# A change to a kernel

A Trainium2 kernel in raw Bass. Each change is traced through the code before it is run; then its result is given, and at the end why.

## The inputs

From the reference program:

~~~python
D_MODEL = 2048
BATCH = 1
SEQ = 256
DEPTH = 2
N_MIXERS = 2
N_S5 = (DEPTH + 1) // 2
N_DSA = DEPTH // 2
S5_GROUP = 16
S5_GROUPS = D_MODEL // S5_GROUP
S5_STATE = 64
DT_MIN = 0.001
DT_MAX = 0.1
N_HEADS = 16
HEAD_DIM = D_MODEL // N_HEADS
IDX_HEADS = 16
IDX_DIM = 64
TOPK_MAX = 256
Q_BLOCK = 128
ROPE_THETA = 10000.0
DSA_IN = 3 * D_MODEL + IDX_HEADS * IDX_DIM + IDX_HEADS + IDX_DIM
D_FF = ((8 * D_MODEL // 3 + 255) // 256) * 256
ALPHA = (2.0 * DEPTH) ** 0.25
BETA = (8.0 * DEPTH) ** -0.25
LN_EPS = 1e-5
kernel_name = "hybrid_s5_dsa_deepnorm_adaln"
_drawn_inputs = setup_inputs
def setup_inputs(seed: int = 0) -> dict:
    key = jax.random.key(seed)
    ks = jax.random.split(key, 24)
    f32 = jnp.float32
    D = D_MODEL
    def nrm(k, shape, scale):
        return jax.random.normal(k, shape, f32) * scale
    x = nrm(ks[0], (BATCH, SEQ, D), 1.0)
    c = nrm(ks[1], (BATCH, D), 1.0)
    positions = (jax.random.randint(ks[2], (BATCH, 1), 0, 4096) + jnp.arange(SEQ)[None, :]).astype(jnp.int32)
    ada_w = nrm(ks[3], (DEPTH, D, 6 * D), 0.1 * D ** -0.5)
    ada_b = nrm(ks[4], (DEPTH, 6 * D), 0.01)
    ln_g = 1.0 + nrm(ks[5], (DEPTH, 2, D), 0.02)
    ln_b = nrm(ks[6], (DEPTH, 2, D), 0.02)
    s5_in_w = nrm(ks[7], (N_S5, D, D), D ** -0.5)
    n_idx = jnp.arange(S5_STATE, dtype=f32)
    s5_a_re = -0.5 * jnp.exp(nrm(ks[8], (N_S5, S5_GROUPS, S5_STATE), 0.05))
    s5_a_im = math.pi * n_idx + nrm(ks[9], (N_S5, S5_GROUPS, S5_STATE), 0.05)
    s5_log_dt = jax.random.uniform(ks[10], (N_S5, S5_GROUPS), f32, math.log(DT_MIN), math.log(DT_MAX))
    s5_b_re = nrm(ks[11], (N_S5, S5_GROUPS, S5_STATE, S5_GROUP), (2 * S5_GROUP) ** -0.5)
    s5_b_im = nrm(ks[12], (N_S5, S5_GROUPS, S5_STATE, S5_GROUP), (2 * S5_GROUP) ** -0.5)
    s5_c_re = nrm(ks[13], (N_S5, S5_GROUPS, S5_GROUP, S5_STATE), S5_STATE ** -0.5)
    s5_c_im = nrm(ks[14], (N_S5, S5_GROUPS, S5_GROUP, S5_STATE), S5_STATE ** -0.5)
    s5_d = nrm(ks[15], (N_S5, D), 1.0)
    s5_glu_w = nrm(ks[16], (N_S5, D, 2 * D), D ** -0.5)
    s5_glu_w = s5_glu_w.at[:, :, :D].multiply(BETA)
    s5_glu_b = nrm(ks[17], (N_S5, 2 * D), 0.01)
    dsa_in_w = nrm(ks[18], (N_DSA, D, DSA_IN), D ** -0.5)
    dsa_out_w = nrm(ks[19], (N_DSA, D, D), BETA * D ** -0.5)
    ffn_w_in = nrm(ks[20], (DEPTH, D, 2 * D_FF), D ** -0.5)
    ffn_w_out = nrm(ks[21], (DEPTH, D_FF, D), BETA * D_FF ** -0.5)
    return {"x": x, "c": c, "positions": positions, "ada_w": ada_w, "ada_b": ada_b,
            "ln_g": ln_g, "ln_b": ln_b, "s5_in_w": s5_in_w, "s5_a_re": s5_a_re, "s5_a_im": s5_a_im,
            "s5_log_dt": s5_log_dt, "s5_b_re": s5_b_re, "s5_b_im": s5_b_im, "s5_c_re": s5_c_re,
            "s5_c_im": s5_c_im, "s5_d": s5_d, "s5_glu_w": s5_glu_w, "s5_glu_b": s5_glu_b,
            "dsa_in_w": dsa_in_w, "dsa_out_w": dsa_out_w, "ffn_w_in": ffn_w_in, "ffn_w_out": ffn_w_out}
def setup_inputs(seed=0):
    import zlib
    import numpy as np
    out = dict(_drawn_inputs(seed))
    spreads = {}
    factors = {'ada_b': 4.95,
     's5_a_re': 64.0,
     's5_a_im': 36.584,
     's5_log_dt': 37.856,
     's5_b_re': 48.496,
     's5_b_im': 51.208,
     's5_c_re': 49.584,
     's5_c_im': 49.576,
     's5_glu_b': 8.0}
    for name, (base, spread) in spreads.items():
        noise = np.random.default_rng([zlib.crc32(name.encode()), seed]).standard_normal(out[name].shape)
        drawn = base * np.exp(spread * noise) if base else spread * noise
        out[name] = __import__('jax').numpy.asarray(drawn.astype(out[name].dtype))
    for name, factor in factors.items():
        out[name] = (out[name] * factor).astype(out[name].dtype)
    return out
~~~

## The kernel

This version passes the check below. Parts that the changes do not touch are left out, as marked.

~~~python
from contextlib import ExitStack
import numpy as np
import concourse.bass as bass
from concourse import mybir
F32 = mybir.dt.float32
F32R = mybir.dt.float32r
I32 = mybir.dt.int32
ALU = mybir.AluOpType
ACT = mybir.ActivationFunctionType
AXX = mybir.AxisListType.X
ds = bass.ds
P = 128
SEQ = 256
TOK = SEQ // P
D = 2048
# ... lines 16 to 29 left out
NB = 512
UK = 2
RING = 4
CW = 1024
HALVES = D // CW
AW = 512
AU = D // P
VUNITS = HALVES * AU
FRONT = 2 * VUNITS
# ... lines 39 to 45 stand in the diff
          (6 * G, 1, 5 * D, 1, None)]
CHUNKS = SEQ // 2
HALF = CHUNKS // 2
LEAD = 16
PAIRS = GROUPS // 2
TWO_PI = 6.283185307179586
C1 = 6.28125
C2 = float(np.float32(int((TWO_PI - C1) * 2 ** 21) / 2 ** 21))
C3 = float(np.float32(TWO_PI - C1 - C2))
# ... lines 55 to 60 left out
    for at, dim in ((0, HD), (HD // 2, IDX_DIM)):
# ... lines 62 to 68 left out
def build(nc, x, c, positions, ada_w, ada_b, ln_g, ln_b, s5_in_w, s5_a_re, s5_a_im, s5_log_dt, s5_b_re, s5_b_im,
          s5_c_re, s5_c_im, s5_d, s5_glu_w, s5_glu_b, dsa_in_w, dsa_out_w, ffn_w_in, ffn_w_out, consts, out):
    ctx = ExitStack()
    with ctx:
        K = 1024
# ... lines 74 to 78 left out
        for name, size in (("xz", 16 * K), ("aT_hi", 16 * K), ("aT_lo", 16 * K), ("w_raw", 16 * K), ("w_hi", 16 * K),
                           ("w_lo", 16 * K), ("hT_hi", 16 * K), ("hT_lo", 16 * K), ("growA", 8 * K), ("growB", 8 * K),
                           ("ada_raw", 16 * K), ("ada_acc", 4 * K), ("brow", 4 * K), ("lnrow", 8 * K), ("stgA", 4 * K),
                           ("stgB", 4 * K), ("uT", 16 * K), ("ident", 512), ("ones", 512), ("parT", 512),
                           ("sin", 768), ("cos", 768), ("modcol", 768), ("phase", 3 * K), ("small", 768)):
            region(name, size)
        base = (nc.sbuf_base + 31) // 32 * 32
        ctx.enter_context(nc.sbuf_tensor("slab", [P, top[0] // 4], F32))
        def at(name, where, shape, dtype=F32, plus=0):
            return nc.alloc_sbuf_tensor_at(name, shape, dtype, offset=base + MAP[where] + plus)
# ... lines 89 to 92 left out
        aT_lo = at("aT_lo", "aT_lo", [P, KT, SEQ], F32R)
        w_raw = at("w_raw", "w_raw", [P, RING, UK, NB])
        w_hi = at("w_hi", "w_hi", [P, RING, UK, NB], F32R)
        w_lo = at("w_lo", "w_lo", [P, RING, UK, NB], F32R)
        w_hi_more = at("w_hi_more", "uT", [P, RING, UK, NB], F32R)
        w_lo_more = at("w_lo_more", "ada_raw", [P, RING, UK, NB], F32R)
        last_row = at("last_row", "hT_hi", [P, 4, 2, NB])
        grow = at("grow", "growA", [P, 2 * D])
        ada_raw = at("ada_raw", "ada_raw", [P, ARING, AW])
# ... lines 102 to 107 stand in the diff
        lnrow = at("lnrow", "lnrow", [P, 2, 2, NB])
        glub = at("glub", "lnrow", [P, 2, NB])
        stg = [at("stgA", "stgA", [P, TOK, NB]), at("stgB", "stgB", [P, TOK, NB])]
        ident = at("ident", "ident", [P, P])
        ones = at("ones", "ones", [P, P])
        parT = at("parT", "parT", [P, P])
        sin_t = at("sin_t", "sin", [P, 192])
        cos_t = at("cos_t", "cos", [P, 192])
        modcol = at("modcol", "modcol", [P, 4 * DEPTH * KT])
        csil = at("csil", "small", [P, KT])
        dcol = at("dcol", "small", [P, KT], plus=64)
        scol = at("scol", "small", [P, KT], plus=128)
        bcol = at("bcol", "small", [P, KT], plus=192)
        stats = at("stats", "small", [P, TOK, 4, 6], plus=256)
        mv = at("mv", "small", [P, TOK, 2], plus=448)
        rstd = at("rstd", "small", [P, TOK, 2], plus=480)
        wic = at("wic", "small", [P, TOK, IDX_HEADS], plus=512)
        soft = at("soft", "small", [P, 4, 4], plus=640)
        uT = at("uT", "uT", [P, KT, SEQ])
        st = at("st", "w_hi", [P, CHUNKS, 2, 4, 2, 8])
        Btab = [[at(f"B{d}_{ri}_tab", w, [P, KT, P], plus=ri * 8 * K) for ri in range(2)] for d, w in ((0, "aT_hi"), (1, "aT_lo"))]
        Ctab = [[at(f"C{d}_{ri}_tab", "growB", [P, KT, P], plus=(2 * d + ri) * 8 * K) for ri in range(2)] for d in range(2)]
        K0 = at("K0", "lnrow", [P, KT, P])
        prod = at("prod", "phase", [P, 2, 2, 4, 2, 8])
        tmp = at("tmp", "phase", [P, 2, 4, 2, 8], plus=1024)
        square = at("square", "phase", [P, 3, PAIRS])
        lam1 = at("lam1", "phase", [P, 2, PAIRS], plus=1536)
        lam4 = at("lam4", "phase", [P, 2, 2, 4, 2, 8], plus=2048)
        Bnat = [at("Bnat_re", "w_hi", [P, STATE, GSIZE]), at("Bnat_im", "w_hi", [P, STATE, GSIZE], plus=4 * K)]
        Cnat = [at("Cnat_re", "w_hi", [P, KT, STATE], plus=8 * K), at("Cnat_im", "w_hi", [P, KT, STATE], plus=12 * K)]
        Bbar = [at("Bbar_re", "w_lo", [P, GSIZE, 2, STATE]), at("Bbar_im", "w_lo", [P, GSIZE, 2, STATE], plus=8 * K)]
        Btmp = [at("Btmp0", "aT_hi", [P, STATE, GSIZE]), at("Btmp1", "aT_hi", [P, STATE, GSIZE], plus=4 * K)]
        Bdiag = [at("Bdiag_re", "hT_hi", [P, PAIRS, 2, GSIZE]), at("Bdiag_im", "hT_hi", [P, PAIRS, 2, GSIZE], plus=8 * K)]
        Cmask = [at("Cmask_re", "hT_lo", [P, KT, 2, STATE]), at("Cmask_im", "hT_lo", [P, KT, 2, STATE], plus=8 * K)]
        BLdiag = [at("BLdiag_re", "w_lo", [P, PAIRS, 2, GSIZE]), at("BLdiag_im", "w_lo", [P, PAIRS, 2, GSIZE], plus=8 * K)]
        wide_tmp = [at("wide_tmp0", "w_hi", [P, PAIRS, 2 * GSIZE]), at("wide_tmp1", "w_hi", [P, PAIRS, 2 * GSIZE], plus=8 * K)]
        scratch = [0]
        def pre(name, shape, dtype=F32):
            t = at(name, "uT", shape, dtype, plus=scratch[0])
# ... lines 147 to 157 left out
        staged = [at(f"staged{n}", "uT", [P, 4, SEQ], plus=scratch[0] + n * 4 * K) for n in range(2)]
# ... lines 159 to 177 left out
        assert scratch[0] <= 16 * K
# ... lines 179 to 181 left out
        kiT = at("kiT", "phase", [P, SEQ], plus=2048)
# ... lines 183 to 185 left out
        score = at("score", "hT_hi", [P, 2, SEQ], plus=2 * K)
        relu = at("relu", "hT_hi", [P, 2, SEQ], plus=4 * K)
        off = at("off", "hT_hi", [P, TOK, SEQ], plus=6 * K)
        best = at("best", "hT_hi", [P, 8], plus=8 * K)
        logit = at("logit", "stgA", [P, 2, SEQ])
        prob = at("prob", "stgA", [P, 2, SEQ], plus=2 * K)
        probT = at("probT", "stgB", [P, 2, SEQ])
        PS = [ctx.enter_context(nc.psum_tensor("psA", [P, TOK, NB], F32)),
              ctx.enter_context(nc.psum_tensor("psB", [P, TOK, NB], F32))]
        T = ctx.enter_context(nc.psum_tensor("psT", [P, 2, NB], F32))
        M = ctx.enter_context(nc.psum_tensor("psM", [P, 2, NB], F32))
        def sem(name):
            return ctx.enter_context(nc.semaphore(name))
        w_landed = [sem(f"w_landed{n}") for n in range(RING)]
        w_hi_ready, w_lo_ready, w_used = sem("w_hi_ready"), sem("w_lo_ready"), sem("w_used")
# ... lines 201 to 207 stand in the diff
        T_full, T_hi, T_free = sem("T_full"), sem("T_hi"), sem("T_free")
        rope_ready, rows_landed, row_used = sem("rope_ready"), [sem("rows_landed0"), sem("rows_landed1")], sem("row_used")
        glub_landed, sigmoid_done = sem("glub_landed"), sem("sigmoid_done")
        xn_ready, scale_ready, h_hi, h_ready = sem("xn_ready"), sem("scale_ready"), sem("h_hi"), sem("h_ready")
        var_ready, std_ready = sem("var_ready"), sem("std_ready")
        gained, half_full, last_landed = sem("gained"), sem("half_full"), sem("last_landed")
        dve = sem("dve")
        const_ready, constants = sem("const_ready"), sem("constants")
        x_landed, in_landed, b_landed, cm_landed = sem("x_landed"), sem("in_landed"), sem("b_landed"), sem("cm_landed")
        pe_prep, act_prep, dve_prep = sem("pe_prep"), sem("act_prep"), sem("dve_prep")
        bu_full, bu_read_act, bu_read_dve = sem("bu_full"), sem("bu_read_act"), sem("bu_read_dve")
        rec, y_full, y_read, gelu_done, g_hi, s5_done = (
            sem("rec"), sem("y_full"), sem("y_read"), sem("gelu_done"), sem("g_hi"), sem("s5_done"))
        gbias_landed, gate_ready, gate_full, gate_done = sem("gbias_landed"), sem("gate_ready"), sem("gate_full"), sem("gate_done")
        idx_full, idx_relu, idx_read, sel_ready = sem("idx_full"), sem("idx_relu"), sem("idx_read"), sem("sel_ready")
        lg_full, lg_ready, exp_done, p_ready, pT_full, pT_ready, o_full, o_hi, o_ready = (
            sem("lg_full"), sem("lg_ready"), sem("exp_done"), sem("p_ready"), sem("pT_full"), sem("pT_ready"),
            sem("o_full"), sem("o_hi"), sem("o_ready"))
        out_ready, out_landed = sem("out_ready"), sem("out_landed")
# ... lines 227 to 237 left out
        glu = Run("glu", 4, s5_glu_w[0], (D, 0), ada=[(0, 3, 0)], before="s5")
        runs = [s5_in, glu]
# ... lines 240 to 258 left out
        unit = turn = hs = aT_parts = norms = 0
        roped = 1
        use = [0, 0]
        for r in runs:
# ... lines 263 to 269 left out
            r.unit, r.turn, r.use, r.roped, r.aT0 = unit, turn, list(use), roped, aT_parts
            unit += r.per * r.n
# ... lines 272 to 278 left out
        UNITS, TURNS, NORMS = unit, turn, norms
        AHEAD = RING - 1
        def splits_last(r):
            return r is runs[-1] or runs[runs.index(r) + 1].before == "ln"
        def split(r, i, s):
            return (s == 1 and i == r.n - 1 and splits_last(r)) or (s == 0 and i == 0 and r.before == "ln")
        def next_of(r):
            return None if r is runs[-1] else runs[runs.index(r) + 1]
# ... lines 287 to 294 left out
        def high(u):
            return w_hi[:, slots[u]] if slots[u] < RING else w_hi_more[:, slots[u] - RING]
        def low(u):
            return w_lo[:, slots[u]] if slots[u] < RING else w_lo_more[:, slots[u] - RING]
# ... lines 299 to 303 left out
        def filled_to(r):
            return r.unit + r.n * r.per if r is s5_in or splits_last(r) else UNITS
# ... lines 306 to 309 left out
        def not_gates(q):
            return sum(streamed(k)[3] is None for k in range(q))
        def ada_at(n, per):
            return [k for k in range(AU) if 1 + k * (per - 5) // AU == n]
        def col_place(a):
            if a < FRONT:
                half, n = divmod(a, VUNITS)
                return n % 2, n // 2, half
            v, n = divmod(a, VUNITS)
            k, half = divmod(n, HALVES)
            return v, k, half
# ... lines 321 to 331 stand in the diff
        def glu_after(n):
            return max(a for a in range(COLS) if col_slots[a] == n) + 1
        def input_bank(n, g):
            return (T, M)[g // 2][:, g % 2] if n % 2 else PS[g // 2][:, g % 2]
        def inputs_read(n):
            return (2 * n, 2 * n) if n <= 4 else (8 + 4 * (n - 4), 8)
        def rec_after(half, c):
            n = c - 1 + LEAD * half
            if n < LEAD:
                return 3 * n + 3
            if n < CHUNKS - 1:
                return 3 * LEAD + 6 * (n - LEAD) + 5 + half
            return 3 * LEAD + 6 * (CHUNKS - 1 - LEAD) + 3 * (n - CHUNKS + 2)
# ... lines 345 to 353 left out
        def closes(r):
            return r is runs[-1] or bool(runs[runs.index(r) + 1].before)
        def product(r, i, s):
            if r is s5_in and i + s == 0:
                return r.unit + crossed.index((r.units - 1, 0)) + 1
            return r.unit + i * r.per + (s + 1) * r.units
# ... lines 360 to 363 left out
        def _(sp):
            sp.dma_start(cst[:], consts).then_inc(in_landed, 16)
            sp.dma_start(cdn[0:KT], c.rearrange("b (t p) -> (b t) p", p=P)).then_inc(in_landed, 16)
            sp.dma_start(cdn[KT:2 * KT], s5_d.rearrange("b (t p) -> (b t) p", p=P)).then_inc(in_landed, 16)
            sp.dma_start(parn[0:64], ln_g.rearrange("i j (t p) -> (i j t) p", p=P)).then_inc(in_landed, 16)
            sp.dma_start(parn[64:128], ln_b.rearrange("i j (t p) -> (i j t) p", p=P)).then_inc(in_landed, 16)
            sp.dma_start(a_re[:], s5_a_re[0]).then_inc(in_landed, 16)
            sp.dma_start(a_im[:], s5_a_im[0]).then_inc(in_landed, 16)
            sp.dma_start(ldt[:], s5_log_dt[0].rearrange("(g o) -> g o", o=1)).then_inc(in_landed, 16)
            for row, c0 in ((0, 0), (32, 3 * D)):
                for layer in range(DEPTH):
                    sp.dma_start(biasn[64 * layer + row:64 * layer + row + 32],
                                 ada_b[layer, c0:c0 + 2 * D].rearrange("(a p) -> a p", p=P)).then_inc(bias_landed, 16)
            sp.dma_start(pos_i[:], positions.rearrange("b (a p) -> p (b a)", p=P), allow_slow_non_contiguous=True).then_inc(in_landed, 16)
            def ada_unit(q, k):
                chunk0, layer, c0, _, _ = streamed(q)
                u = q * AU + k
                if u >= ARING:
                    sp.wait_ge(ada_used, u - ARING + 1)
                sp.dma_start(ada_raw[:, k % ARING],
                             ada_w[layer, k * P:(k + 1) * P, c0 + (q - chunk0) * AW:c0 + (q - chunk0 + 1) * AW]
                             ).then_inc(ada_landed[k % ARING], 16)
            def col_unit(a):
                v, k, half = col_place(a)
                c0 = (D, 0, 2 * D, 4 * D, 3 * D)[v] + half * CW
                if col_tenant(a) >= 0:
                    sp.wait_ge(col_used, col_tenant(a) + 1)
                sp.dma_start(col_tile(a), ada_w[0, k * P:(k + 1) * P, c0:c0 + CW]).then_inc(col_landed[col_slot(a)[0]], 16)
            def w_unit(r, i, n):
                s, k = divmod(n, r.units)
                if r is s5_in and i == 0:
                    k, s = crossed[n]
                row = r.row + k * UK * P
                col = r.col[s] + i * r.step
                slot = (r.unit + i * r.per + n) % RING
                sp.dma_start(w_raw[:, slot, :, 0:r.width],
                             r.w[row:row + UK * P, col:col + r.width].rearrange("(k p) n -> p k n", p=P)
                             ).then_inc(w_landed[slot], 16)
            sp.dma_start(Bnat[0][:], s5_b_re[0]).then_inc(b_landed, 16)
            sp.dma_start(Bnat[1][:], s5_b_im[0]).then_inc(b_landed, 16)
            for a in range(MIXED):
                col_unit(a)
                if a == 3:
                    for ri, src in ((0, s5_c_re), (1, s5_c_im)):
                        sp.dma_start(Cnat[ri][:], src[0].rearrange("(t g) q n -> (g q) t n", g=8)).then_inc(cm_landed, 16)
                if a == AU:
                    sp.dma_start(xz[:], x.rearrange("b (a p) d -> p (b a) d", p=P)).then_inc(x_landed, 16)
            for n in range(8):
                if n < RING:
                    sp.wait_ge(col_used, MIXED - CRING + n + 1)
                else:
                    sp.wait_ge(w_lo_ready, n - RING + 1)
                w_unit(s5_in, 0, n)
                for a in range(MIXED + sum(beside[:max(0, n - 1)]), MIXED + sum(beside[:n])):
                    col_unit(a)
            for r in runs:
# ... lines 420 to 430 stand in the diff
                            sp.wait_ge(w_lo_ready, u - RING + 2)
                        elif u >= 8 and not (r is glu and i == 0 and n == r.units):
                            sp.wait_ge(w_lo_ready, u - RING + 1)
                        if u >= 8:
                            w_unit(r, i, n)
                        if q is not None:
                            first = r is glu and i == 0
                            if first and n == RING:
                                sp.wait_ge(y_full, 4)
                            if i == 1 and n == 0 and r.before == "ln":
                                sp.wait_ge(w_used, product(r, 0, 0))
# ... lines 442 to 446 left out
            for n in range(4 * TOK):
                t, chunk = divmod(n, 4)
                sp.wait_ge(out_ready, n + 1)
                sp.dma_start(out.rearrange("b (a p) d -> p (b a) d", p=P)[:, t, chunk * NB:(chunk + 1) * NB],
                             xz[:, t, chunk * NB:(chunk + 1) * NB]).then_inc(out_landed, 16)
            sp.wait_ge(out_landed, 16 * 4 * TOK)
        @block.gpsimd
        def _(pool):
            nc.gpsimd.memset(ident[:], 0.0).then_inc(const_ready, 1)
            nc.gpsimd.memset(ones[:], 1.0).then_inc(constants, 1)
            pool.wait_ge(const_ready, 1)
            nc.gpsimd.affine_select(out=ident[:], in_=ident[:], compare_op=ALU.not_equal, fill=1.0, base=0,
# ... lines 459 to 461 left out
            def load_brow(q):
                chunk0, layer, c0, gate, _ = streamed(q)
                if gate is None:
# ... lines 465 to 468 left out
                pool.dma_start(brow[:], ada_b[layer:layer + 1, c0:c0 + AW].to_broadcast([P, AW])).then_inc(brow_landed, 16)
            def load_rows(norm, chunk):
                if 4 * norm + chunk >= 2:
                    pool.wait_ge(row_used, 4 * norm + chunk - 1)
                for which, src in ((0, ln_g), (1, ln_b)):
                    pool.dma_start(lnrow[:, chunk % 2, which],
                                   src[norm // 2, norm % 2:norm % 2 + 1, chunk * NB:(chunk + 1) * NB].to_broadcast([P, NB])
                                   ).then_inc(rows_landed[chunk % 2], 16)
            for r in runs:
                if r.before == "ln":
                    if r.norm == 0:
                        pool.wait_ge(ps_free[1], glu.use[1] + glu.n)
# ... lines 481 to 484 left out
                if r is glu:
                    pool.wait_ge(col_used, FRONT + 1)
                    for j in range(4):
                        pool.dma_start(gate_bias[32 * j:32 * j + 32], ada_b[0:1, 2 * D + j * NB:2 * D + (j + 1) * NB].to_broadcast([32, NB])
                                       ).then_inc(gbias_landed, 16)
                    pool.wait_ge(y_full, 4)
                if r is attn_out:
                    pool.wait_ge(w_used, r.unit)
# ... lines 493 to 498 left out
                for i in range(r.n):
                    q = chunk_of(r, i)
                    if r.kind == "glu":
                        pool.wait_ge(ps_free[1], r.use[1] + i)
                        for which, c0 in ((0, D), (1, 0)):
                            pool.dma_start(glub[:, which], s5_glu_b[0:1, c0 + i * NB:c0 + (i + 1) * NB].to_broadcast([P, NB])).then_inc(glub_landed, 16)
                    if q is not None:
                        load_brow(q)
            pool.wait_ge(w_used, runs[-1].unit)
# ... lines 508 to 513 left out
        def _(act):
            sent = [0]
            def hi_unit(u):
                act.wait_ge(w_landed[u % RING], (u // RING + 1) * 16)
                if tenants[u] >= 0:
                    act.wait_ge(w_used, tenants[u] + 1)
                elif slots[u] >= RING:
                    act.wait_ge(s5_done, 8)
                nc.scalar.activation(high(u), w_raw[:, u % RING], ACT.Copy).then_inc(w_hi_ready, 1)
                sent[0] = u + 1
# ... lines 524 to 531 left out
            nc.scalar.activation(csil[:], T[:, 0, 0:KT], ACT.Silu).then_inc(act_prep, 1)
            nc.scalar.activation(dcol[:], T[:, 0, KT:2 * KT], ACT.Copy)
            nc.scalar.activation(modcol[:], T[:, 0, 2 * P:3 * P], ACT.Copy).then_inc(bias_ready, 1)
            nc.scalar.activation(parT[:], T[:, 0, P:2 * P], ACT.Copy).then_inc(act_prep, 1)
# ... lines 536 to 538 left out
            def table(n):
# ... lines 540 to 542 left out
                nc.scalar.activation(tab[:, 4 * j:4 * j + 4, :], PS[n % 2][:, n // 2 % 2].rearrange("p (j m) -> p j m", m=P),
                                     ACT.Copy).then_inc(act_prep, 1)
            def read_row(half):
                act.wait_ge(col_used, (half + 1) * VUNITS)
                nc.scalar.activation(front_row[:, half], M[:, 0], ACT.Copy).then_inc(rows_read, 1)
# ... lines 548 to 557 left out
            def h_high(g):
                act.wait_ge(T_free, s5_in.hturn + g + 1)
                nc.scalar.activation(hT_hi[:, 4 * g:4 * g + 4], staged[g % 2][:], ACT.Copy).then_inc(h_hi, 1)
# ... lines 561 to 573 left out
            def half_h(r, t, g):
# ... lines 575 to 580 left out
                for j in range(4):
                    k = 4 * g + j
                    ins = nc.scalar.activation(h32[:, j], T[:, g % 2, j * P:(j + 1) * P], ACT.Identity,
# ... lines 584 to 586 left out
                nc.scalar.activation(hT_hi[:, 4 * g:4 * g + 4, t * P:(t + 1) * P], h32, ACT.Copy).then_inc(h_hi, 1)
            def across(r):
                new = next_of(r)
                finish(r, r.n - 1, 0)
                end = r.unit + r.n * r.per
                hi_to(end - r.units, r.units, end)
                if new is None:
# ... lines 594 to 596 left out
                u = new.unit
                hi_unit(u)
                std(new.norm, 0)
                hi_unit(u + 1)
                half_h(new, 0, 0)
                hi_unit(u + 2)
                half_h(new, 0, 1)
                hi_unit(u + 3)
                half_h(new, 0, 2)
                hi_unit(u + 4)
                half_h(new, 0, 3)
                hi_unit(u + 5)
                std(new.norm, 1)
                hi_unit(u + 6)
                half_h(new, 1, 0)
                hi_unit(u + 7)
                for g in range(1, 4):
                    half_h(new, 1, g)
                hi_to(u + new.units - 1, AHEAD, UNITS)
            def read_T(r, i, k, dst, hi=False):
                act.wait_ge(T_full, r.turn + i * r.turns + (k + 1))
                n = dst.shape[1] if len(dst.shape) > 2 else 1
                src = T[:].rearrange("p a (b t) -> p (a b) t", t=SEQ)
                src = src[:, 0:n] if len(dst.shape) > 2 else src[:, 0]
                ins = nc.scalar.activation(dst, src, ACT.Copy)
                ins.then_inc(T_hi if hi else T_free, 1)
            def gelu(n):
                act.wait_ge(y_read, n + 1)
                part = (uT[:, 8:16, 0:P], uT[:, 0:8, :], uT[:, 8:16, P:2 * P])[n]
                nc.scalar.activation(part, part, ACT.Gelu_apprx_tanh).then_inc(gelu_done, 1)
            def g_high(k):
                act.wait_ge(gelu_done, 2 + k // 4)
                nc.scalar.activation(hT_hi[:, 2 * k:2 * k + 2], uT[:, 2 * k:2 * k + 2], ACT.Copy).then_inc(g_hi, 1)
            def s5():
                act.wait_ge(w_used, glu.unit)
                for n in range(8):
                    act.wait_ge(bu_full, n + 1)
# ... lines 634 to 652 stand in the diff
                for k in range(4, 8):
                    g_high(k)
            def attention():
                n = 0
                for t in range(TOK):
                    for h in range(IDX_HEADS):
                        act.wait_ge(idx_full, n + 1)
                        if n >= 2:
                            act.wait_ge(idx_read, n - 1)
                        else:
                            act.wait_ge(w_used, attn_out.unit)
                        nc.scalar.activation(relu[:, n % 2, 0:(t + 1) * P], PS[h % 2][:, h // 2 % 2, 0:(t + 1) * P],
                                             ACT.Relu, scale=IDX_DIM ** -0.5).then_inc(idx_relu, 1)
                        n += 1
                for a in range(TOK * HEADS + 2):
# ... lines 668 to 674 left out
                    if 1 <= a <= TOK * HEADS:
# ... lines 676 to 678 left out
                        nc.scalar.activation(probT[:, b % 2, 0:N], T[:, b % 2, 0:N], ACT.Copy).then_inc(pT_ready, 1)
                    if a >= 5 and a % 4 == 1:
# ... lines 681 to 683 left out
                        nc.scalar.activation(hT_hi[:, h:h + 4, t * P:(t + 1) * P],
                                             M[:, g % 2].rearrange("p (h t) -> p h t", t=P), ACT.Copy).then_inc(o_hi, 1)
            def finish(r, i, s):
                if r.kind in ("u", "v") or (r.kind == "ff" and s == 0):
                    act.wait_ge(w_used, product(r, i, s))
                if r.kind == "u":
                    nc.scalar.activation(stg[s][:], PS[s][:], ACT.Copy).then_inc(ps_free[s], 1)
                if r.kind == "ff" and s == 0:
                    act.wait_ge(ps_free[1], r.use[1] + i)
                    nc.scalar.activation(stg[0][:], PS[0][:], ACT.Silu).then_inc(ps_free[0], 1)
                if r.kind == "glu" and s == 0:
                    act.wait_ge(ps_free[0], r.use[0] + i + 1)
                    nc.scalar.activation(stg[0][:], stg[0][:], ACT.Sigmoid).then_inc(sigmoid_done, 1)
                if r.kind == "v":
                    nc.scalar.activation(v[:, :, cols(i, s)], PS[s][:], ACT.Copy).then_inc(ps_free[s], 1)
# ... lines 699 to 751 left out
        def _(vec):
# ... lines 753 to 759 left out
            def lo_unit(u):
                vec.wait_ge(w_hi_ready, u + 1)
                V.tensor_tensor(low(u), w_raw[:, u % RING], high(u).bitcast(F32), ALU.subtract).then_inc(w_lo_ready, 1)
                sent[0] = u + 1
# ... lines 764 to 909 left out
            def masked(n):
                vec.wait_ge(pe_prep, 28 + n)
                V.tensor_tensor(K0[:, 4 * n:4 * n + 4], PS[n % 2][:, n // 2 % 2].rearrange("p (j m) -> p j m", m=P),
                                cst[:, 98:98 + P].unsqueeze(1).to_broadcast([P, 4, P]), ALU.mult).then_inc(dve_prep, 1)
# ... lines 914 to 948 left out
                ins = V.tensor_tensor(stg[1][:, t], PS[1][:, t], other, ALU.add if r.kind == "glu" else ALU.mult)
# ... lines 950 to 959 left out
            def gated(i):
                vec.wait_ge(sigmoid_done, i + 1)
                vec.wait_ge(gate_done, 4)
# ... lines 963 to 975 left out
            def across(r):
# ... lines 977 to 1018 left out
                lo_to(u + new.units - 1, AHEAD, UNITS)
            def affine(norm, chunk, scale):
                vec.wait_ge(rows_landed[chunk % 2], 32 * (2 * norm + chunk // 2 + 1))
                part = xz[:, :, chunk * NB:(chunk + 1) * NB]
                gain, bias = (lnrow[:, chunk % 2, w].unsqueeze(1).to_broadcast([P, TOK, NB]) for w in range(2))
# ... lines 1024 to 1028 left out
            def states(slot):
                halves = [h for h in range(2) if 1 <= slot + 1 - LEAD * h < CHUNKS]
                for h in halves:
                    c = slot + 1 - LEAD * h
                    if c > 1:
                        vec.wait_ge(rec, rec_after(h, c - 1))
                    state = st[:, c - 1, h].rearrange("p g r f -> p (g r f)").unsqueeze(1).to_broadcast([P, 2, PAIRS])
                    V.tensor_tensor(prod[:, :, h].rearrange("p w g r f -> p w (g r f)"), state,
                                    lam4[:, :, h].rearrange("p w g r f -> p w (g r f)"), ALU.mult).then_inc(rec, 1)
                for h in halves:
                    c = slot + 1 - LEAD * h
                    vec.wait_ge(rec, rec_after(h, c) - 2 * len(halves))
                    V.tensor_tensor(tmp[:, h], prod[:, :, h, :, 0].rearrange("p w g f -> p g w f"),
                                    prod[:, :, h, :, 1].rearrange("p w g f -> p g w f"), ALU.add).then_inc(rec, 1)
                for h in halves:
                    c = slot + 1 - LEAD * h
                    vec.wait_ge(rec, rec_after(h, c) - len(halves))
                    state = st[:, c, h].rearrange("p g r f -> p (g r f)")
                    V.tensor_tensor(state, tmp[:, h].rearrange("p g w f -> p (g w f)"), state, ALU.add).then_inc(rec, 1)
            def skip(n):
                vec.wait_ge(y_full, (1, 3, 4)[n])
                for f in range(0 if n == 1 else 8, 8 if n == 1 else 16):
                    if n == 1:
                        src, tok = PS[f // 4][:, f // 2 % 2, f % 2 * SEQ:(f % 2 + 1) * SEQ], slice(0, SEQ)
                    else:
                        src, tok = T[:, f // 4 % 2, f % 4 * P:(f % 4 + 1) * P], slice(n // 2 * P, (n // 2 + 1) * P)
# ... lines 1055 to 1057 left out
                ins.then_inc(y_read, 1)
# ... lines 1059 to 1062 left out
            def s5():
# ... lines 1064 to 1070 left out
                for slot in range(CHUNKS - 1 + LEAD):
                    if slot == LEAD:
                        vec.wait_ge(bu_read_act, 24)
                    states(slot)
                    if slot == 66:
                        vec.wait_ge(col_used, 3 * VUNITS)
                        vec.wait_ge(gbias_landed, 64)
                        V.scalar_tensor_tensor(out=gate_row[:], in0=M[:, 0], scalar=1.0, in1=gate_bias[:], op0=ALU.add, op1=ALU.add
                                               ).then_inc(gate_ready, 1)
# ... lines 1080 to 1089 stand in the diff
            def rope(r, i, s, heads, half, table):
                vec.wait_ge(w_used, product(r, i, s))
                vec.wait_ge(T_full, r.turn + i * r.turns + (s - 1 if s else -1) if r.kind != "ki" else r.turn)
                vec.wait_ge(rope_ready, r.roped + i * r.blocks + s)
                c0 = IDX_HEADS if r.kind == "ki" else 0
                wide = heads * 2 * half
                for t in range(TOK):
                    at0 = t * half + (0 if table == "h" else 2 * (HD // 2))
                    shape = [P, heads, 2, half]
                    cosb, sinb = (w[:, at0:at0 + half].unsqueeze(1).unsqueeze(1).to_broadcast(shape) for w in (cos_t, sin_t))
                    src = PS[s][:, t, c0:c0 + wide].rearrange("p (h x d) -> p h x d", x=2, d=half)
# ... lines 1101 to 1111 left out
            def attention():
# ... lines 1113 to 1140 left out
                def o_lo(g):
                    t, h = divmod(4 * g, HEADS)
                    vec.wait_ge(o_hi, g + 1)
                    V.tensor_tensor(hT_lo[:, h:h + 4, t * P:(t + 1) * P], M[:, g % 2].rearrange("p (h t) -> p h t", t=P),
                                    hT_hi[:, h:h + 4, t * P:(t + 1) * P].bitcast(F32), ALU.subtract).then_inc(o_ready, 1)
                for a in range(A + 1):
                    if a < A:
# ... lines 1148 to 1152 left out
                        link(V.scalar_tensor_tensor(out=logit[:, a % 2, 0:N], in0=PS[a % 2][:, a // 2 % 2, 0:N], scalar=HD ** -0.5,
# ... lines 1154 to 1166 left out
            def finish(r, i, s):
                full = r.use[s] + i + 1
                if r.kind == "z":
# ... lines 1170 to 1173 left out
                    V.tensor_tensor(stg[s][:], PS[s][:], g, ALU.mult).then_inc(ps_free[s], 1)
# ... lines 1175 to 1194 left out
                if r.kind == "ff" and s == 1:
                    vec.wait_ge(ps_free[0], r.use[0] + i + 1)
                    vec.wait_ge(w_used, product(r, i, 1))
                    V.tensor_tensor(stg[1][:], stg[0][:], PS[1][:], ALU.mult).then_inc(ps_free[1], 1)
# ... lines 1199 to 1263 left out
        def _(pe):
            MM = nc.tensor.matmul
# ... lines 1266 to 1287 left out
            def col_units(first, end):
                for a in range(first, end, HALVES):
                    v, k, _ = col_place(a)
                    if a < FRONT:
                        if a == VUNITS:
                            pe.wait_ge(rows_read, 1)
                        for w in range(2):
                            pe.wait_ge(col_landed[col_slot(a + w)[0]], col_slot(a + w)[1])
                        for w in range(2):
                            for b in range(2):
                                row = 32 * (2 * w + b)
                                ins = MM(M[row:row + 32, 0], csil[:, k:k + 1].to_broadcast([P, 32]),
                                         col_tile(a + w)[:, b * NB:(b + 1) * NB], start=k == 0, stop=k == AU - 1)
                            ins.then_inc(col_used, 1)
                        continue
                    if v == 2 and k == 0:
                        pe.wait_ge(bu_read_act, inputs_read(8)[0])
                    if v == 4 and k == 0:
                        pe.wait_ge(gate_ready, 1)
                    for half in range(HALVES):
                        pe.wait_ge(col_landed[col_slot(a + half)[0]], col_slot(a + half)[1])
                    for half in range(HALVES):
                        for b in range(2):
                            row = 32 * (2 * half + b)
                            ins = MM(M[row:row + 32, v % 2], csil[:, k:k + 1].to_broadcast([P, 32]),
                                     col_tile(a + half)[:, b * NB:(b + 1) * NB], start=k == 0, stop=k == AU - 1)
                        ins.then_inc(col_used, 1)
            def turn_row(v, bank, row):
                pe.wait_ge(rows_read, v + 1)
# ... lines 1317 to 1332 left out
            nc.tensor.transpose(T[:, 0, P:2 * P], parn[:], ident[:]).then_inc(pe_prep, 1)
# ... lines 1334 to 1336 left out
            nc.tensor.transpose(T[:, 1, 0:P], lam_twice[0][:].rearrange("p a n -> p (a n)"), ident[:]).then_inc(pe_prep, 1)
            nc.tensor.transpose(T[:, 1, P:2 * P], lam_twice[1][:].rearrange("p a n -> p (a n)"), ident[:]).then_inc(pe_prep, 1)
# ... lines 1339 to 1380 left out
            for n in range(16, 24):
                if n < 20:
                    col_units(8 + 2 * n, 10 + 2 * n)
                table(n)
            def crossing():
                pe.wait_ge(act_prep, 29)
                for n in range(s5_in.per):
                    k, s = crossed[n]
                    if 0 < n < 8:
                        col_units(MIXED + sum(beside[:n - 1]), MIXED + sum(beside[:n]))
                    if n == 2:
                        turn_x(s5_in, 2)
                    if n == 6:
                        pe.wait_ge(cols_added, 2)
                        turn_row(1, M[:, 1], front_row[:, 1])
# ... lines 1396 to 1402 left out
            def inputs(n):
# ... lines 1404 to 1410 left out
                for f2 in range(2):
                    f = 2 * n + f2
                    for ri in range(2):
                        for d in range(2):
                            for g in range(4):
                                rows, c0 = slice(32 * g, 32 * g + 32), (2 * f2 + ri) * CHUNKS
                                ins = MM(input_bank(n, g)[:, c0 + d:c0 + CHUNKS], Btab[d][ri][rows, f, :],
# ... lines 1418 to 1420 left out
            def outputs(n, between):
                half, c0 = ((1, 0), (0, 0), (0, HALF), (1, HALF))[n]
                def place(f, d):
                    if half:
                        return T[:, f // 4 % 2, (f % 4 * 2 + d) * HALF:(f % 4 * 2 + d + 1) * HALF]
                    return PS[f // 4][:, f // 2 % 2, (f % 2 * 2 + d) * CHUNKS + c0:(f % 2 * 2 + d) * CHUNKS + c0 + HALF]
                per = 4 if half else 2
                for f in range(8 * half, 8 * half + 8):
                    MM(place(f, 1), K0[:, f], uT[:, f, 2 * c0 + 1:2 * (c0 + HALF):2], start=n != 2 and f % per == 0, stop=False)
                pe.wait_ge(rec, rec_after(half, c0 + HALF - 1))
                for f in range(8 * half, 8 * half + 8):
                    for d in range(2):
                        for ri in range(2):
                            for g in range(4):
                                rows = slice(32 * g, 32 * g + 32)
                                ins = MM(place(f, d)[rows], Ctab[d][ri][:, f, rows], st[:, c0:c0 + HALF, half, g, ri, f % 8],
                                         start=False, stop=n != 1 and f % per == per - 1 and d + ri == 2)
                    if f % 2:
                        col_units(between, between + 2)
                        between += 2
                ins.then_inc(y_full, 1)
# ... lines 1442 to 1460 stand in the diff
                pe.wait_ge(T_free, attn_out.turn)
                pe.wait_ge(ps_free[0], attn_out.use[0])
                pe.wait_ge(ps_free[1], attn_out.use[1])
                for t in range(TOK):
                    N = (t + 1) * P
                    for h in range(IDX_HEADS):
                        if n >= 4:
                            pe.wait_ge(idx_relu, n - 3)
                        rows = slice(64 * (h % 2), 64 * (h % 2) + 64)
                        MM(PS[h % 2][:, h // 2 % 2, 0:N], qiT[rows, h // 2, t * P:(t + 1) * P], kiT[rows, 0:N],
# ... lines 1471 to 1475 left out
                def logits(a):
# ... lines 1477 to 1480 left out
                    MM(PS[a % 2][:, a // 2 % 2, 0:N], qkT[:, h, t * P:(t + 1) * P], qkT[:, HEADS + h, 0:N],
# ... lines 1482 to 1484 left out
                for a in range(A + 2):
                    if a + 2 < A:
                        logits(a + 2)
                    if 1 <= a <= A:
# ... lines 1489 to 1492 left out
                        for k in range(b // HEADS + 1):
                            ins = nc.tensor.transpose(T[:, b % 2, k * P:(k + 1) * P], prob[:, b % 2, k * P:(k + 1) * P], ident[:])
                        ins.then_inc(pT_full, 1)
                    if a >= 2:
# ... lines 1497 to 1501 left out
                        for k in range(t + 1):
                            ins = MM(M[:, b // 4 % 2, b % 4 * P:(b % 4 + 1) * P], v[:, k, h * P:(h + 1) * P],
# ... lines 1504 to 1506 left out
            def turn(r, i, s):
# ... lines 1508 to 1512 left out
                if r.kind == "ki":
                    pe.wait_ge(rope_ready, r.roped + 1)
                    pe.wait_ge(T_free, r.turn)
                    for t in range(TOK):
                        ins = nc.tensor.transpose(T[:, 0, t * P:(t + 1) * P], stg[0][:, t, 0:P], ident[:])
                    ins.then_inc(T_full, 1)
            def operands(r, i, s, k, t=None):
                if r.kind == "z" and r.before is None:
                    pe.wait_ge(T_free, ff_turn + k // 2 + 1)
                    return aT_hi, aT_lo
                if r.kind == "glu":
# ... lines 1524 to 1528 left out
                elif r.before == "ln":
                    pe.wait_ge(h_ready, r.h0 + 4 * (TOK - 1 if t is None else t) + k // 2 + 1)
# ... lines 1531 to 1539 left out
            def across(r):
# ... lines 1541 to 1557 left out
                for t in range(TOK):
                    for k in range(new.units):
# ... lines 1560 to 1565 left out
                        if t == 0:
                            pe.wait_ge(w_lo_ready, new.unit + k + 1)
# ... lines 1568 to 1626 left out
~~~

## The check

Each version is built for the chip and then run in the instruction-level simulator with its race detector on. The run must end, and the outputs must be finite and agree with the reference within bounds. A version can fail by a data race, a semaphore race, a deadlock, NaN or inf, wrong values, a read of memory that it has not written, or a refusal by the build. The simulator fills memory that was never written with NaN and refuses most reads of bytes that still belong to an earlier tile.

## Change 1, to the kernel above

~~~diff
--- before.py
+++ after.py
@@ -39,7 +39,10 @@
 COLS = 5 * VUNITS
 CRING = 8
 MIXED = FRONT - AU
-GROW_UNITS = 56
+GROW_UNITS = 72
+STATE_UNITS = 80
+STATE_SLOTS = (8, 9, 10, 11, 12, 13, 6, 8, 9, 10, 11, 12, 13, 6, 12, 13)
+TILES = 14
 ARING = 8
 G = D // AW
 STREAM = [(0, 0, 5 * D, 1, None), (G, 1, 2 * D, 0, None), (2 * G, 1, 0, None, 4 * KT), (4 * G, 1, 3 * D, None, 6 * KT),
@@ -102,6 +105,7 @@
         ada_acc = at("ada_acc", "ada_acc", [P, AW])
         brow = at("brow", "brow", [P, AW])
         col_raw = [at("col_raw0", "w_raw", [P, 4, CW]), at("col_raw1", "growA", [P, 2, CW]), at("col_raw2", "stgA", [P, 2, CW])]
+        col_raw += [at("col_raw3", "w_lo", [P, 4, CW]), at("col_raw4", "w_hi", [P, 2, CW], plus=8 * K)]
         late_row = at("late_row", "stgB", [P, 2, NB])
         gate_row = at("gate_row", "stgB", [P, NB])
         gate_bias = at("gate_bias", "stgB", [P, NB], plus=2 * K)
@@ -201,7 +205,7 @@
         ada_landed = [sem(f"ada_landed{n}") for n in range(ARING)]
         ada_used, brow_landed, chunk_summed, chunk_stored = (sem("ada_used"), sem("brow_landed"), sem("chunk_summed"),
                                                           sem("chunk_stored"))
-        col_landed = [sem(f"col_landed{n}") for n in range(CRING)]
+        col_landed = [sem(f"col_landed{n}") for n in range(TILES)]
         rows_read, rows_turned, cols_added = sem("rows_read"), sem("rows_turned"), sem("cols_added")
         col_used, bias_landed, bias_ready = sem("col_used"), sem("bias_landed"), sem("bias_ready")
         ps_free = [sem("psA_free"), sem("psB_free")]
@@ -321,11 +325,14 @@
         col_slots = [a % CRING if a < MIXED else CRING // 2 + a % (CRING // 2) for a in range(FRONT)]
         beside = (4, 4, 4, 2, 2, 0, 0, 0)
         crossed = [(k, s) for k in range(6) for s in range(2)] + [(6, 0), (7, 0), (6, 1), (7, 1)]
-        col_slots += [m % 7 if m < GROW_UNITS else (0, 1, 2, 3, 6)[(m - GROW_UNITS) % 5] for m in range(COLS - FRONT)]
+        col_slots += [m % 7 if m < GROW_UNITS else (0, 1, 2, 3, 6)[(m - GROW_UNITS) % 5] for m in range(STATE_UNITS)]
+        col_slots += STATE_SLOTS
         def col_slot(a):
             return col_slots[a], 16 * col_slots[:a + 1].count(col_slots[a])
         def col_tile(a):
             n = col_slot(a)[0]
+            if n >= CRING:
+                return col_raw[3][:, n - 8] if n < 12 else col_raw[4][:, n - 12]
             return col_raw[0][:, n] if n < RING else col_raw[n // 2 - 1][:, n % 2]
         def col_tenant(a):
             return max((b for b in range(a) if col_slots[b] == col_slots[a]), default=-1)
@@ -420,11 +427,20 @@
                 if r is glu:
                     sp.wait_ge(w_lo_ready, glu.unit)
                     for a in range(FRONT, COLS):
+                        if a == FRONT + STATE_UNITS:
+                            sp.wait_ge(y_full, 2)
+                            sp.wait_ge(rec, rec_after(1, HALF + 1))
+                        if a == COLS - 8:
+                            for n in range(2):
+                                sp.wait_ge(col_used, glu_after(n))
+                                w_unit(glu, 0, n)
                         col_unit(a)
                 for i in range(r.n):
                     q = chunk_of(r, i)
                     for n in range(r.per):
                         u = r.unit + i * r.per + n
+                        if r is glu and i == 0 and n < 2:
+                            continue
                         if r is glu and i == 0 and n < RING:
                             sp.wait_ge(col_used, glu_after(n))
                         elif r is glu and i == 0 and n == r.units - 1:
@@ -634,19 +650,21 @@
                     for g in range(2 if n < 4 else 4):
                         out_, in_ = states_of(n, g)
                         nc.scalar.activation(out_, in_, ACT.Copy).then_inc(bu_read_act, 1)
+                gelu(0)
+                act.wait_ge(col_used, 4 * VUNITS)
+                nc.scalar.activation(late_row[:, 0], M[:, 1], ACT.Copy).then_inc(rows_read, 1)
                 act.wait_ge(col_used, FRONT + GROW_UNITS)
                 for j in range(4):
                     act.wait_ge(gate_full, j + 1)
-                    nc.scalar.activation(grow[:, j * NB:(j + 1) * NB], PS[j // 2][:, j % 2], ACT.Copy).then_inc(gate_done, 1)
-                gelu(0)
-                act.wait_ge(col_used, 4 * VUNITS)
-                nc.scalar.activation(late_row[:, 0], M[:, 1], ACT.Copy).then_inc(rows_read, 1)
+                    nc.scalar.activation(grow[:, j * NB:(j + 1) * NB], T[:, j % 2], ACT.Copy).then_inc(gate_done, 1)
                 gelu(1)
-                for n in range(AHEAD):
+                for n in range(2):
                     hi_unit(glu.unit + n)
                 act.wait_ge(y_full, 4)
                 for k in range(4):
                     g_high(k)
+                act.wait_ge(col_used, glu_after(12))
+                hi_unit(glu.unit + 2)
                 gelu(2)
                 act.wait_ge(col_used, 5 * VUNITS)
                 nc.scalar.activation(late_row[:, 1], M[:, 0], ACT.Copy).then_inc(rows_read, 1)
@@ -1080,10 +1098,13 @@
                     if slot == 108:
                         skip(0)
                 skip(1)
-                for n in range(AHEAD):
+                for n in range(2):
+                    vec.wait_ge(col_used, glu_after(8 + n))
                     lo_unit(glu.unit + n)
                 g_low(0)
                 g_low(1)
+                vec.wait_ge(col_used, glu_after(10))
+                lo_unit(glu.unit + 2)
                 skip(2)
                 for k in range(2, 8):
                     g_low(k)
@@ -1442,19 +1463,20 @@
             def s5():
                 for n in range(8):
                     inputs(n)
-                col_units(FRONT, FRONT + 44)
+                col_units(FRONT, FRONT + 56)
+                outputs(0, FRONT + 56)
+                outputs(1, FRONT + 64)
+                pe.wait_ge(y_read, 1)
                 pe.wait_ge(gate_ready, 1)
                 for j in range(4):
-                    ins = MM(PS[j // 2][:, j % 2], ident[:, 32 * j:32 * j + 1].to_broadcast([P, P]), gate_row[:], start=True, stop=True)
-                    ins.then_inc(gate_full, 1)
-                col_units(FRONT + 44, FRONT + 56)
-                outputs(0, FRONT + 56)
-                pe.wait_ge(gate_done, 4)
-                outputs(1, FRONT + 64)
+                    if j == 2:
+                        pe.wait_ge(gate_done, 2)
+                    MM(T[:, j % 2], ident[:, 32 * j:32 * j + 1].to_broadcast([P, P]), gate_row[:], start=True, stop=True
+                       ).then_inc(gate_full, 1)
                 col_units(FRONT + 72, FRONT + 76)
                 outputs(2, FRONT + 76)
                 col_units(FRONT + 84, FRONT + 88)
-                pe.wait_ge(y_read, 1)
+                pe.wait_ge(gate_done, 4)
                 outputs(3, FRONT + 88)
             def attention():
                 n = 0
~~~

### Trace

1. Hunks in order.
- Constants: GROW_UNITS goes from 56 to 72; STATE_UNITS, STATE_SLOTS and TILES are new.
- Buffers: `col_raw3` over `w_lo` (16K) and `col_raw4` over `w_hi` + 8K (8K).
- Semaphores: `col_landed` has 14 entries.
- Slot map: `col_slots` and `col_tile` reach slots 8 to 13.
- SP: waits on `y_full` 2 and `rec` before the last 16 units; the first two glu weight units move ahead of the last 8 column units; a `continue` skips n < 2.
- ACT `s5`: `gelu(0)` and the `late_row[:, 0]` copy move before the gate copies, which now read T; two hi units go early and one later.
- DVE `s5`: lo units are split, with `col_used` waits.
- PE `s5`: the gate matmuls move from PS, before `outputs(0)`, to T, after `outputs(1)`; the `gate_done` waits move.

2. Slot map. VUNITS = 32, FRONT = 64, COLS = 160. With m = a − 64, m 0..71 use m % 7. m 72..79 use 0,1,2,3,6,0,1,2. m 80..95 use STATE_SLOTS (16 entries), so 72 + 8 + 16 = 96 and the list is complete. Slots 4 and 5 (growA) are last used at m = 67 and 68. ACT's `act.wait_ge(col_used, FRONT + GROW_UNITS)` is 136 and covers them before `grow` is written.

3. Do the new tiles overlap live state? `st` holds 512 bytes per chunk from `w_hi`, 64K in all. Slots 12 and 13 (`w_hi` + 8K) lie on chunks 16..31, and slots 8..11 (`w_lo`) on chunks 32..63.
- `outputs(0)` and `outputs(1)` read chunks 0..63 of both halves, and SP waits `y_full` 2.
- The recurrence reads chunk 63 when it computes chunk 64. SP waits `rec_after(1, 65)`: n = 80, value 48 + 384 + 6 = 438, past that read. Half 0 runs 16 slots ahead.
- `outputs(2)` and `outputs(3)` read chunks 64..127, which lie in hT_hi and hT_lo.

The overlay is ordered.

4. Can the column ring deadlock? PE takes m 0..55, then 56..63 in `outputs(0)`, 64..71 in `outputs(1)`, 72..75, 76..83 in `outputs(2)`, 84..87, and 88..95 in `outputs(3)`.
- At m = 80 SP waits `y_full` 2, which `outputs(1)` gives with units up to m = 71 only.
- m 80..85 have no earlier tenant in their slots. m = 86 (slot 6) follows m = 76. m = 87 (slot 8) waits `col_used` 145, met inside `outputs(2)`.
- At a = 152 SP waits `glu_after(0)` = 142 and `glu_after(1)` = 143, also met inside `outputs(2)`.
- m = 91 waits 149, after the m 84..87 group. m = 94 waits 156 and m = 95 waits 157, both met by earlier pairs of `outputs(3)`.

No cycle appears here.

5. Glu weight units. Assuming the unseen `slots` list gives units 0..2 ring slots 0..2, the hi writes for 0 and 1 fall on `w_hi` 0..8K (chunks 0..15). They follow `gelu(1)`, hence `y_read` 2 and `y_full` 3. The lo writes 0 and 1 fall on column slots 8 and 9, and DVE waits 152 and 153. Unit 2 waits `glu_after(12)` = 159 on ACT and `glu_after(10)` = 154 on DVE. DVE at 153 needs m = 88 from `outputs(3)`, which needs `gate_done` 4 and the finished recurrence; neither needs those lo units.

6. The SP `continue`. Does it drop adaLN units at n = 0 or 1? The body holding those calls (442 to 446) is left out. The printed `if first and n == RING:` hints that the first iteration starts them later, but this stays undecided.

7. PSUM for the gate. T was filled by `outputs(0)` and read by DVE's `skip(0)`. PE now has `pe.wait_ge(y_read, 1)` before writing T. For j = 2 it waits `gate_done` 2, so ACT has read both banks; `outputs(3)` writes T after `gate_done` 4. PS is no longer touched by the gate, so `outputs(2)` with `start=False` still continues the banks that `outputs(1)` opened. `outputs(3)` has n = 3 and starts its banks at f = 8 and f = 12. T is clean.

8. The SBUF operand of the gate. PE reads `gate_row[:]` as the moving operand. The declarations are `late_row = at("late_row", "stgB", [P, 2, NB])` and `gate_row = at("gate_row", "stgB", [P, NB])`, neither with `plus`. Thus `late_row[:, 0]` is stgB bytes 0..2047 of every partition, exactly the bytes of `gate_row`. Is the moved ACT write still after PE's read?
- Before the change ACT ran the four `act.wait_ge(gate_full, j + 1)` and then wrote `late_row[:, 0]`, so every gate matmul had completed.
- Now ACT runs `gelu(0)` (`y_read` 1), `act.wait_ge(col_used, 4 * VUNITS)` (128), then the copy of M[:, 1] into `late_row[:, 0]`. Only afterwards does it wait on `gate_full`.
- PE reaches 128 at m = 63, the last pair of `outputs(0)`. It then runs `outputs(1)`, waits `y_read` 1 and `gate_ready` 1, and issues matmul j = 0.

Both sides are released by the same `y_read` 1. No printed wait of either covers the other: ACT has no `gate_full` wait before the write, and PE has no `rows_read` wait of that count in `s5`, `outputs` or the later `col_units`. The Trainium skill's architecture page says engines run in parallel and synchronise only through semaphores. Matmuls 0 and 1 therefore read `gate_row` with nothing ordering them against ACT's write.

9. Matmuls 2 and 3. PE waits `gate_done` 2, which ACT increments only after its `late_row[:, 0]` copy in its own order. So j = 2 and j = 3 read the shift row in place of the gate sum on every schedule. Columns 1024..2047 of `grow` would then hold wrong finite values, even if j = 0 and 1 won the race.

10. DVE's earlier write of `gate_row` at slot 66 precedes `y_read` 1, which is given at slot 108, so it is ordered before both parties. `late_row[:, 1]` overlies `gate_bias`; it is written after `col_used` 160, long after DVE read the bias. Only `late_row[:, 0]` is at fault.

11. Weighing. The unordered pair of step 8 exists whatever the timing: ACT's write of stgB bytes 0..2047 against PE's reads for j = 0 and 1. The wrong half of the gate in step 9 is equally certain but would show only when the outputs are compared, after the race detector meets the accesses. The unseen part of step 6 does not alter this. The forecast is a data race on `gate_row`/`late_row`, with wrong values as the second-ranked result.

Verdict before the run: it fails with a data race (chance of passing: 4 in 100).

### Result

The version failed with a data race.

~~~text
RaceCondition: Single-core race (core 0)
READ(gate_row_70) without proper synchronization with prior op WRITE(late_row_69) which is Activation instruction #120, but this READ is only synchronized with Activation instructions through #118.
Prior Instruction I-3303 : ACT Activation wait:S[col_used]>=128 out=[dt.float32@late_row_69_set:[[1024, 128], [1, 512]]] in=[dt.float32@psM_set+512:[[1024, 128], [1, 512]], 0, 1, 0] func=ActivationFunctionType.Copy  update:S[rows_read]++1
Current Instruction I-13925 :  PE Matmult wait:S[gate_ready]>=1 out=[dt.float32@psT_set:[[1024, 128], [1, 512]]] in=[dt.float32@gate_row_70_set:[[512, 128], [1, 512]], dt.float32@ident_76_set:[[128, 128], [0, 128]]] start_tensor_calc=True stop_tensor_calc=True tile_size=(128, 128) tile_position=(0, 0)  update:S[gate_full]++1
~~~

## Trying a fix

Step 8 found this. The prior WRITE, I-3303, waiting `col_used` 128, is ACT's moved `late_row[:, 0]` copy; the READ, I-13925, is PE's gate matmul of `gate_row`. Restoring the copy behind the four `gate_full` waits also cures step 9, whereas PE waiting on the copy would not.

~~~diff
--- before.py
+++ after.py
@@ -652,10 +652,10 @@
                         nc.scalar.activation(out_, in_, ACT.Copy).then_inc(bu_read_act, 1)
                 gelu(0)
-                act.wait_ge(col_used, 4 * VUNITS)
-                nc.scalar.activation(late_row[:, 0], M[:, 1], ACT.Copy).then_inc(rows_read, 1)
                 act.wait_ge(col_used, FRONT + GROW_UNITS)
                 for j in range(4):
                     act.wait_ge(gate_full, j + 1)
                     nc.scalar.activation(grow[:, j * NB:(j + 1) * NB], T[:, j % 2], ACT.Copy).then_inc(gate_done, 1)
+                act.wait_ge(col_used, 4 * VUNITS)
+                nc.scalar.activation(late_row[:, 0], M[:, 1], ACT.Copy).then_inc(rows_read, 1)
                 gelu(1)
                 for n in range(2):
~~~

ACT overwrites `gate_row` only after `gate_full` 4, when all four matmuls have read it. Bank 1 of M keeps its row, since the remaining v = 4 units write bank 0. The gate matmuls need no later `rows_read`, so no printed wait closes a cycle, and the counts stay the same. The remaining risk is a second fault in the new overlays or in lines 442 to 446, which the SP `continue` skips; the printed orders make that less likely. Chance of passing: 86 in 100.

The patched version failed with a data race.

~~~text
RaceCondition: Single-core race (core 0)
WRITE(w_hi_55) without proper synchronization with prior op READ(col_raw4_68) which is PE instruction #1588, but this WRITE is only synchronized with PE instructions through #1581.
Prior Instruction I-14107 :  PE Matmult out=[dt.float32@psM_set+65536:[[1024, 32], [1, 512]]] in=[dt.float32@col_raw4_68_set+1024:[[2048, 128], [1, 512]], dt.float32@csil_82_set+10:[[16, 128], [0, 32]]] start_tensor_calc=False stop_tensor_calc=False tile_size=(128, 32) tile_position=(0, 64) 
Current Instruction I-3317 : ACT Activation wait:S[w_used]>=29 out=[dt.float32r@w_hi_55_set+3072:[[4096, 128], [1, 1024]]] in=[dt.float32@w_raw_54_set:[[4096, 128], [1, 1024]], 0, 1, 0] func=ActivationFunctionType.Copy  update:S[w_hi_ready]++1
~~~

### A second try, on top of the first

The first fault is gone: ACT passes the copy, and a second race it hid shows. The READ, I-14107, takes `col_raw4` at 1024, column slot 13, with `csil` column 10: v = 4, half 1, a = 149, m = 85. The WRITE, I-3317, fills `w_hi` at 3072, high slot 3, from `w_raw` slot 0; it is likely glu's first unit. Step 5's assumption of high slots 0..2 therefore fails. The change's `for n in range(2)` of hi units follows only `gelu(1)`, with no `col_used` wait. Slot 13 is last used at m = 95, so `glu_after(13)` is 160. ACT needs that wait before its first hi unit. The same slip is on DVE: low slot 3 is column slot 11, whose `glu_after(11)` is 155 and covers slots 8 to 11, against the printed 152.

~~~diff
--- before.py
+++ after.py
@@ -659,4 +659,5 @@
                 nc.scalar.activation(late_row[:, 0], M[:, 1], ACT.Copy).then_inc(rows_read, 1)
                 gelu(1)
+                act.wait_ge(col_used, glu_after(13))
                 for n in range(2):
                     hi_unit(glu.unit + n)
@@ -1100,5 +1101,5 @@
                 skip(1)
                 for n in range(2):
-                    vec.wait_ge(col_used, glu_after(8 + n))
+                    vec.wait_ge(col_used, glu_after(11))
                     lo_unit(glu.unit + n)
                 g_low(0)
~~~

At 160 every column tile has been read, so early hi units are safe in any slot, and lo units follow 155 and `w_hi_ready`. PE reaches 160 in `outputs(3)`, which needs `gate_done` 4, given before this wait, and the recurrence, finished before DVE's lo units. SP sends the last columns without waiting on hi or lo units, so no cycle appears. A third fault in left-out lines, such as the stream beside the SP `continue`, remains possible. Chance of passing: 83 in 100.

The patched version passed the check.

The pass confirms both orders: the `late_row[:, 0]` copy after the gate matmuls, and the hi units after the last column unit. It cures both faults, though it was not run on a chip. It gives up part of the change, the early hi units beside the end of `outputs(3)`. By the code DVE's wait is redundant, as `w_hi_ready` follows ACT's 160; no run tested it alone. "safe in any slot" holds only for `w_hi` slots 0 to 3. Re-laying `STATE_SLOTS` is another place to mend.

## Why change 1 failed

The deciding rule is that two accesses to the same bytes by two engines, at least one of them a write, must be ordered by a semaphore wait or a chain of waits. It comes from the messages and from the Trainium skill's architecture page. In the passing kernel the four `gate_full` waits stood before the copy, so every gate matmul had completed.

The second fault falls under the same rule. A column tile laid over `w_hi` or `w_lo` must be read out before `high(u)` or `low(u)` is written there, and the place is set by `slots[u]`, not by the unit's number. Before the change no column tile lay over `w_hi` or `w_lo`.

A chip is exposed to both faults, since on it too the engines are ordered only by semaphores.

The trace in hindsight. Step 8 decided the first failure, with the right cause: the aliasing of `late_row[:, 0]` and `gate_row`, and the missing wait.

Step 5 hid the second fault. It assumed that glu units 0 to 2 take ring slots 0 to 2, and the second message shows an early hi unit in slot 3 of `w_hi`. It takes its data from `w_raw` slot 0, which among the three early units is unit 0, because `hi_unit` reads unit u from `w_raw` slot `u % RING` and `glu.unit` is a multiple of RING. So the waits 152 for lo unit 0 and 159 for hi unit 2 were fitted to a false layout. Where units 1 and 2 lie stays unprinted; the patched version does not depend on it as long as they are in slots 0 to 3.

One false statement is in step 4: "m = 91 waits 149, after the m 84..87 group". Slot 12's tenant is m = 84 (a = 148), so 149 is met by the first unit of that group; the finding that no cycle appears is untouched, and the patched version ran to its end.

Step 9's wrong values follow from the code, but no run reached a comparison with that fault in place. Its "shift row" is wrong: the row at column offset 4 * D is the scale row. Step 6 rested on left-out lines; the patched version keeps the `continue` and passes, so it does no harm that the check can see.

To carry over. When a wait-and-copy block is moved on one engine, list the buffers that share any byte with its output, and check that the waits which kept their last reader ahead of the write still come before it. When a new tile is laid over a ring, take each writer's slot from the slot list, or wait until all the overlaid tiles have been read.
